# A change to a kernel

A Trainium2 kernel in raw Bass. Each change is traced through the code before it is run; then its result is given, and at the end why.

## The inputs

From the reference program:

~~~python
D_MODEL = 2048
BATCH = 1
SEQ = 512
DEPTH = 1
DEC_BATCH = 8
DEC_SEQ = 4
PAST_LEN = 1024
PAGE_SIZE = 128
N_META = 16
HEAD_DIM = 64
ATTN_WIDTH = D_MODEL // 2
N_HEADS = ATTN_WIDTH // HEAD_DIM
N_KV_HEADS = 2
GROUP = N_HEADS // N_KV_HEADS
KV_WIDTH = N_KV_HEADS * HEAD_DIM
WINDOW = 128
BLOCK = WINDOW
CONV_CH = D_MODEL - ATTN_WIDTH
CONV_WIDTH = 31
MIX_WIDTH = ATTN_WIDTH + CONV_CH
IN_COLS = ATTN_WIDTH + 2 * KV_WIDTH + 2 * CONV_CH
D_FF = 5504
FFN_CONV_WIDTH = 3
LN_EPS = 1e-5
ALPHA = (2 * DEPTH) ** 0.25
BETA = (8 * DEPTH) ** -0.25
kernel_name = 'hymba_conformer_swa_sink_convffn_step'
_drawn_inputs = setup_inputs
def setup_inputs(seed: int = 0) -> dict:
    key = jax.random.key(seed)
    ks = jax.random.split(key, 24)
    def nrm(k, shape, scale):
        return jax.random.normal(k, shape, jnp.float32) * scale
    return {
        'x_prompt': nrm(ks[0], (BATCH, SEQ, D_MODEL), 1.0),
        'x_sample': nrm(ks[1], (DEC_BATCH, DEC_SEQ, D_MODEL), 1.0),
        'state_attn_k': nrm(ks[2], (DEPTH, DEC_BATCH, WINDOW, N_KV_HEADS, HEAD_DIM), 1.0),
        'state_attn_v': nrm(ks[3], (DEPTH, DEC_BATCH, WINDOW, N_KV_HEADS, HEAD_DIM), 1.0),
        'state_conv': nrm(ks[4], (DEPTH, DEC_BATCH, CONV_WIDTH - 1, CONV_CH), 0.5),
        'state_ffn_conv': nrm(ks[5], (DEPTH, DEC_BATCH, FFN_CONV_WIDTH - 1, 2 * D_FF), 1.0),
        'meta_tokens': nrm(ks[6], (N_META, D_MODEL), 1.0),
        'w_in': nrm(ks[7], (DEPTH, D_MODEL, IN_COLS), D_MODEL ** -0.5),
        'b_in': nrm(ks[8], (DEPTH, IN_COLS), 0.02),
        'attn_sinks': nrm(ks[9], (DEPTH, N_HEADS), 1.0),
        'conv_w': nrm(ks[10], (DEPTH, CONV_WIDTH, CONV_CH), CONV_WIDTH ** -0.5),
        'conv_b': nrm(ks[11], (DEPTH, CONV_CH), 0.02),
        'conv_ln_g': 1.0 + nrm(ks[12], (DEPTH, CONV_CH), 0.02),
        'conv_ln_b': nrm(ks[13], (DEPTH, CONV_CH), 0.02),
        'w_out': nrm(ks[14], (DEPTH, MIX_WIDTH, D_MODEL), MIX_WIDTH ** -0.5 * BETA),
        'b_out': nrm(ks[15], (DEPTH, D_MODEL), 0.02),
        'ln1_g': 1.0 + nrm(ks[16], (DEPTH, D_MODEL), 0.02),
        'ln1_b': nrm(ks[17], (DEPTH, D_MODEL), 0.02),
        'ffn_w_up': nrm(ks[18], (DEPTH, D_MODEL, 2 * D_FF), D_MODEL ** -0.5),
        'ffn_conv_w': nrm(ks[19], (DEPTH, FFN_CONV_WIDTH, 2 * D_FF), FFN_CONV_WIDTH ** -0.5),
        'ffn_conv_b': nrm(ks[20], (DEPTH, 2 * D_FF), 0.02),
        'ffn_w_down': nrm(ks[21], (DEPTH, D_FF, D_MODEL), D_FF ** -0.5 * BETA),
        'ln2_g': 1.0 + nrm(ks[22], (DEPTH, D_MODEL), 0.02),
        'ln2_b': nrm(ks[23], (DEPTH, D_MODEL), 0.02),
    }
def setup_inputs(seed=0):
    import zlib
    import numpy as np
    out = dict(_drawn_inputs(seed))
    spreads = {}
    factors = {'b_in': 2.712,
     'attn_sinks': 8.0,
     'conv_b': 6.563,
     'conv_ln_g': 8.0,
     'conv_ln_b': 8.0,
     'b_out': 3.197,
     'ln1_g': 2.787,
     'ln1_b': 2.713,
     'ffn_conv_b': 6.999,
     'ln2_g': 2.828,
     'ln2_b': 2.878}
    for name, (base, spread) in spreads.items():
        noise = np.random.default_rng([zlib.crc32(name.encode()), seed]).standard_normal(out[name].shape)
        drawn = base * np.exp(spread * noise) if base else spread * noise
        out[name] = __import__('jax').numpy.asarray(drawn.astype(out[name].dtype))
    for name, factor in factors.items():
        out[name] = (out[name] * factor).astype(out[name].dtype)
    return out
~~~

## The kernel

This version passes the check below. Parts that the changes do not touch are left out, as marked.

~~~python
from contextlib import ExitStack, contextmanager
import numpy as np
import concourse.bass as bass
from concourse import mybir
F32 = mybir.dt.float32
F32R = mybir.dt.float32r
BF16 = mybir.dt.bfloat16
ALU = mybir.AluOpType
ACT = mybir.ActivationFunctionType
AX = mybir.AxisListType
P = 128
D_MODEL = 2048
# ... lines 13 to 29 left out
KT = D_MODEL // P
# ... lines 31 to 38 left out
FT = D_FF // P
# ... lines 40 to 53 left out
N_PROD = 7
# ... lines 55 to 113 left out
class Steps:
# ... lines 115 to 119 left out
    def wait(self, back=0):
        self.eng.wait_ge(self.sem, self.base + self.n - back)
    @contextmanager
    def loop(self, count, per):
        start = self.base + self.n
        with self.eng.Fori(0, count) as i:
# ... lines 126 to 129 left out
def build(nc, dram):
    ctx = ExitStack()
    with ctx:
# ... lines 133 to 204 left out
        raw_a11 = left("raw_a11", [P, 1024])
        sum_1 = left("sum_1", [P, 1024])
# ... lines 207 to 212 left out
        sum_2 = left("sum_2", [P, 1024])
# ... lines 214 to 305 left out
            return q // 2 + 8 * (q % 2)
        def row_final(q):
            return N_PROD * (LAST8 + q // 2) + 6 + q % 2
        first_half, second_half = slice(W0, W0 + HT), slice(W0 + HT, TOK)
        half_cols = (first_half, second_half)
        def acc_of(m):
            return m if m < N_PLAIN else ROW_PAIRS[(m - N_PLAIN) % 3]
        def out_hi(i):
            return w_hi[:, i % 3, :] if i % 3 < 2 else w_hi3[:, :]
        def out_lo(i):
            return w_lo[:, i % 3, :] if i % 3 < 2 else w_lo3[:, :]
        def out_raw(i):
            return stage[:, i % 3, :] if i % 3 < 2 else sum_3[:, :]
        def nth(f, j):
            return f * N_PROD + j + 1 if not (isinstance(f, int) and f < 2) else MADE[f][j]
        def nth_used(f, j):
# ... lines 322 to 327 stand in the diff
            return 7 if block_one(f) else 4
        def row_and_square(m, h):
            square = 2 * KT + m % 4
            return resid[:, m:square + 1:square - m, half_cols[h]]
        def group_rows(g, t, h):
            return resid[:, 2 * g + 8 * t:2 * g + 8 * t + 2, half_cols[h]]
        def group_comb(j, g, b):
            return comb[:, POS[j], 2 * g:2 * g + 2, b, :]
        def group_sum(j, g):
            return comb_sum[j][:, 2 * g:2 * g + 2, 1, :]
        def twice(b):
            return bank(b).unsqueeze(1).broadcast_to([P, 2, HT])
        def prod_comb(j, k, b):
            return comb[:, POS[j], k, b, :]
        def sem(name):
            return ctx.enter_context(nc.semaphore(name))
# ... lines 344 to 363 left out
        a11_in, s1_in, s3_in, a12_in, a22_in = sem("a11_in"), sem("s1_in"), sem("s3_in"), sem("a12_in"), sem("a22_in")
        s1_summed, s3_summed, s2_made, s4_made, s2_loaded, s2_first, s4_first = sem("s1_summed"), sem("s3_summed"), sem("s2_made"), sem("s4_made"), sem("s2_loaded"), sem("s2_first"), sem("s4_first")
        up_hi, up_lo, up_used = sem("up_hi"), sem("up_lo"), sem("up_used")
# ... lines 367 to 388 left out
        def _(sp):
# ... lines 390 to 407 left out
            sp.wait_ge(v_ready, 1)
            sp.dma_start(dram["o_pv"], vT[:, KCOLS - N_SAMPLE - WINDOW:KCOLS - N_SAMPLE]).then_inc(stored, 16)
            sp.dma_start(dram["o_sv_new"], vT[:, KCOLS - N_SAMPLE:KCOLS]).then_inc(stored, 16)
            sp.wait_ge(att_loaded, 64)
            sp.dma_start(dram["o_sk_old"], k_hist[:, :, DEC_T:WINDOW]).then_inc(stored, 16)
            sp.dma_start(dram["o_sv_old"], v_hist[DEC_T:WINDOW, :, :]).then_inc(stored, 16)
            with sp.Fori(0, (OUT_A - 10) // 2) as i:
                for s in range(2):
                    load_half(i * 2 + (10 + s), s, ws[bass.ds(i * 2 + (10 + s), 1)].rearrange("a p c -> (a p) c"))
            def load_out(i):
                if i < 2:
                    sp.wait_ge(lo_ready, OUT_A - 1 + i)
                elif i >= 3:
                    sp.wait_ge(lo_ready, OUT_A + i - 2)
                src = ws[OUT_A + i % KT] if i < N_OUT else dram["w_up"][i - N_OUT]
                sp.dma_start(out_raw(i), src).then_inc(out_in[i % 3], 16)
# ... lines 424 to 430 stand in the diff
                sp.dma_start(sum_3[:, :], quarter(f, 0)).then_inc(s3_in, 16)
            def load_a12(f):
                sp.dma_start(raw_a12[:, :], quarter(f, 1)).then_inc(a12_in, 16)
            def load_a22(f):
                sp.dma_start(raw_a22[:, :], quarter(f, 3)).then_inc(a22_in, 16)
            def spill(f, p):
# ... lines 437 to 451 stand in the diff
                load_a22(f + 1)
            for i in range(N_PASS):
                if i == 2:
                    sp.wait_ge(ln_out, CT)
                if i == KT + 4:
                    sp.wait_ge(attn_out, KT)
                    sp.dma_start(sum_2[:, :], dram["w_up"][2]).then_inc(s2_loaded, 16)
                    load_s1(0)
                load_out(i)
                if i == 3:
                    sp.wait_ge(half_used, OUT_A)
                    load_a11(1)
                    sp.dma_start(early_a12[:, :], quarter(1, 1)).then_inc(x_loaded[0], 16)
            sp.wait_ge(up_lo, nth(0, 0))
            load_s3(0)
            def spill_rows(k, done):
                sp.wait_ge(x1_ready, KT + 4 * (k // 2) + 4)
                sp.dma_start(dram["x1_spill"][:, k::8, :], resid[:, k:KT:8, D0:]).then_inc(done, 16)
            for k in range(4):
                spill_rows(k, x1_early)
            sp.wait_ge(x1_early, 64)
            sp.wait_ge(t_made, 8)
            load_a22(0)
            for k in range(4, 6):
                spill_rows(k, x1_spilled)
            sp.wait_ge(up_lo, nth(0, 2))
            load_s1(1)
            for k in range(6, 8):
                spill_rows(k, x1_spilled)
            sp.wait_ge(up_lo, nth(0, 3))
# ... lines 482 to 492 stand in the diff
                up_loads(f, (f - 1) % 3)
            def load_first(d):
                sp.dma_start(first_raw[d % 3][:, :], dram["w_first"][M_FIRST[d]]).then_inc(out_in[d % 3], 16)
            def load_pair(p):
                t1 = F_TILES + 2 * PAIRS * (p // PAIRS) + p % PAIRS
                dst = (tails[:, 4 * (p % 2):4 * (p % 2) + 2, PAIRS * P:PAIRS * P + HD],
                       pieces[:, :, :] if p % 2 else tails[:, 2:4, PAIRS * P:PAIRS * P + HD])
                if p >= 2:
                    for j in (0, 4, 6, 5):
                        sp.wait_ge(item_lo[j], p - 1)
                for t, d in zip((t1, t1 + PAIRS), dst):
                    sp.dma_start(d, halves(dram["act_spill"][t])).then_inc(pair_in[p % 2], 16)
            def quarter_down(b, q):
                c, i = b // 8, b % 8
                return dram["w_down"][(c * 8 + i) * 4 + q]
            def load_d_a11(b):
                sp.dma_start(d_a11[:, :], quarter_down(b, 0)).then_inc(a11_in, 16)
            def load_d_a12(b):
                sp.dma_start(d_a12[:, :], quarter_down(b, 1)).then_inc(a12_in, 16)
            def load_d_a22(b):
                sp.dma_start(d_a22[:, :], quarter_down(b, 3)).then_inc(a22_in, 16)
            def load_d_s1(b):
                sp.dma_start(d_s1[b % 2][:, :], quarter_down(b, 2)).then_inc(s1_ins[b % 2], 16)
# ... lines 516 to 522 stand in the diff
            sp.wait_ge(up_lo, last + 4)
# ... lines 524 to 530 stand in the diff
            sp.wait_ge(up_lo, last + 6)
            load_d_a22(0)
            for d in range(3, N_FIRST):
                sp.wait_ge(up_lo, N_UP + d - 2)
                load_first(d)
                if d == 4:
                    sp.wait_ge(up_used, N_UP)
                    sp.wait_ge(act_spilled, 16 * (FT - 2))
                    load_pair(0)
                    load_pair(1)
                if d == 8:
                    spill(FT - 1, (FT - 1) % 3)
                    for a in range(2):
                        sp.wait_ge(saved[a], FT)
                    sp.dma_start(dram["o_sf"], f_state[:, :, :, :]).then_inc(states_out, 16)
                    sp.dma_start(dram["o_pf"], f_last[:, :, :, :]).then_inc(states_out, 16)
                if d in (9, 11, 13):
                    load_pair(2 + (d - 9) // 2)
# ... lines 549 to 566 stand in the diff
                    load_d_s3(b + 2)
                if c + 1 < CHUNKS and i == 0:
                    load_pair(PAIRS * (c + 1))
                    load_pair(PAIRS * (c + 1) + 1)
                if c + 1 < CHUNKS and i == 4:
                    load_pair(PAIRS * (c + 1) + 3)
                if b + 1 < N_BLOCKS:
                    sp.wait_ge(up_lo, nth_down(b, 6))
                    load_d_a22(b + 1)
# ... lines 576 to 582 stand in the diff
                    load_pair(PAIRS * (c + 1) + 4)
            for a, b in zip(Y_PARTS, Y_PARTS[1:]):
                sp.wait_ge(y_ready, b)
                sp.dma_start(dram["yT"][:, a:b, :], resid[:, a:b, D0:]).then_inc(stored, 16)
            sp.wait_ge(stored, 16 * (6 + len(Y_PARTS) - 1))
        @block.tensor
        def _(pe):
            def half(n, slot, a, rhs_hi, rhs_lo, cut, k0=0, nk=8, first=True, last=True, ready=None):
                pe.wait_ge(lo_ready, n + 1)
                for k in range(nk):
                    if ready is not None:
                        ready(k)
                    t, w = k0 + k, slice(k * P, (k + 1) * P)
                    terms = [(w_hi, rhs_hi), (w_hi, rhs_lo), (w_lo, rhs_hi)]
                    for q, (wt, x) in enumerate(terms):
                        for h, (c0, c1) in enumerate(cut):
                            mm = pe.matmul(acc[:, a, h, 0:c1 - c0], wt[:, slot, w], x[:, t, c0:c1],
# ... lines 600 to 673 left out
            def head_step(j, n, even, first=False, last=False):
# ... lines 675 to 682 left out
                else:
                    if not (isinstance(j, int) and j == 1):
# ... lines 685 to 722 left out
            with pe.Fori(0, (QT - 4) // 2) as i:
# ... lines 724 to 833 left out
            def early_product(f, j, hi, lo):
                pe.wait_ge(up_lo, nth(f, j))
# ... lines 836 to 838 left out
            def up_product(f, j, n, made=None):
                pe.wait_ge(up_lo, nth(f, j))
# ... lines 841 to 845 left out
            def up_block(f, n):
                if not block_one(f):
                    pe.wait_ge(c11_made, f)
                    up_product(f, 0, n)
                pe.wait_ge(c21_made, f)
                up_product(f, 1, n + 1)
                pe.wait_ge(c12_made, f)
                up_product(f, 2, n + 2)
                up_rest(f, n, early=block_one(f))
# ... lines 855 to 876 left out
            up_block(1, N_PROD)
            with pe.Fori(0, (FT - 4) // 3) as i:
                for b in range(3):
                    up_block(i * 3 + (2 + b), N_PROD * (2 + b))
            for f in range(FT - 2, FT):
                up_block(f, N_PROD * f)
            def first_free(d):
                if d >= 4:
                    pe.wait_ge(f_out, d - 3)
                elif d == 0:
                    pe.wait_ge(c11_made, FT)
                    pe.wait_ge(c21_made, FT)
                elif d == 1:
                    pe.wait_ge(c12_made, FT)
            def first_tile(d):
                n = N_UP + d
                pe.wait_ge(up_lo, n + 1)
# ... lines 894 to 917 left out
            def down_product(b, s):
                n, j, c = DOWN0 + N_PROD * b + s, ORD[s], b // 8
                a = d_bank(b, s)
                pe.wait_ge(up_lo, n + 1)
# ... lines 922 to 951 left out
        def _(act):
# ... lines 953 to 1019 left out
            def conv_squares(j):
                act.wait_ge(centred, j + 1)
                if not (isinstance(j, int) and j == 0):
# ... lines 1023 to 1025 left out
            def head_step(j, n, even, first=False, last=False):
# ... lines 1027 to 1034 left out
                if not first:
                    attn_part(j - 1)
                    if not (isinstance(j, int) and j == 1):
# ... lines 1038 to 1070 left out
            with act.Fori(0, (QT - 4) // 2) as i:
# ... lines 1072 to 1148 left out
            def early_weight_top(k):
                if k:
                    act.wait_ge(x_loaded[0], 32)
                else:
                    act.wait_ge(a11_in, 16)
                act.activation(early_hi[k][:, :], (raw_a11, early_a12)[k][:, :], ACT.Copy).then_inc(up_hi, 1)
# ... lines 1155 to 1162 left out
                if i == KT + 2:
                    row_mean(0)
                if i == KT + 3:
                    row_dev(0)
            for i in range(2):
                row_square(N_OUT - 2 + i)
                if N_OUT + i - KT - 6 in ROWS_AT:
                    first_rows(ROWS_AT.index(N_OUT + i - KT - 6))
            def square(q):
                act.wait_ge(down_added, row_final(q))
                if q >= 2:
                    act.wait_ge(sq_summed, max(1, q - 2))
                act.activation(sq2[:, q % 2, D0:], resid[:, last_row(q), D0:], ACT.Square).then_inc(squared, 1)
            def up_hi_of(n, src):
                act.activation(whi(n), src[:, :], ACT.Copy).then_inc(up_hi, 1)
            def slot_free(f, j):
# ... lines 1179 to 1191 stand in the diff
            def hi_s3(f, n):
# ... lines 1193 to 1209 stand in the diff
            act.wait_ge(up_used, 1)
            act.activation(p_one[:, :], bank(4), ACT.Copy).then_inc(p1_copied, 1)
            hi_s2(0, 1)
            act.wait_ge(up_used, nth_used(1, 0))
            act.activation(first_product(1), bank(c11_bank(1)), ACT.Copy).then_inc(p1_copied, 1)
            def second_rows(g):
                act.wait_ge(row_scaled, KT + 2 * g + 2)
                for t in range(2):
                    for k in (2 * g, 2 * g + 1):
                        x1_tile(1, k + 8 * t)
            def group_top(j, g, src):
                act.activation(group_comb(j, g, 0), src, ACT.Copy).then_inc(comb_hi, 1)
            def sum_top(j, g):
                act.wait_ge(t_made, 4 * g + T_AT[j])
                group_top(j, g, group_sum(j, g))
            second_rows(0)
            second_rows(1)
            act.wait_ge(up_lo, nth(0, 4))
# ... lines 1228 to 1247 left out
            def tap0(f, a):
                act.wait_ge(hist_in[a], f + 1)
                if not (isinstance(f, int) and f == 0):
# ... lines 1251 to 1264 left out
            def up_first(f, n):
                slot_free(f, 2)
                hi_s1(f, n + 2)
                tap0_up(f - 1)
                if not block_one(f):
                    act.wait_ge(up_used, f * N_PROD + 1)
                    act.activation(p_one[:, :], bank(4), ACT.Copy).then_inc(p1_copied, 1)
                hi_s3(f, n + 3)
                tap0_gate(f - 1)
                if not block_one(f):
                    slot_free(f, 4)
                    hi_a12(f, n + 4)
                silu(f - 1)
                slot_free(f, 5)
                hi_a22(f, n + 5)
                slot_free(f, 6)
                hi_s4(f, n + 6)
                act.wait_ge(up_used, nth_used(f, 4))
                act.wait_ge(taps_done[0], f)
                act.activation(hbuf[:, 0, 0:H_FIRST], bank(c11_bank(f), U0 - W0), ACT.Copy).then_inc(c11_made, 1)
            def up_next(f, n):
                if not (isinstance(f, int) and f == 0):
                    hi_a11(f + 1, n + 7)
                    slot_free(f, 8)
                else:
                    act.wait_ge(up_used, nth_used(0, 5))
                hi_s2(f + 1, n + 8)
            act.wait_ge(x1_early, 64)
            act.wait_ge(x1_spilled, 64)
            act.wait_ge(comb_ready, ALL_COMB)
            act.activation(hbuf[:, 0, 0:H_FIRST], bank(4, U0 - W0), ACT.Copy).then_inc(c11_made, 1)
# ... lines 1296 to 1302 stand in the diff
            for f in range(FT - 2, FT - 1):
                up_first(f, N_PROD * f)
                up_next(f, N_PROD * f)
            def weight_top(n, src):
                act.activation(whi(n)[:, 0:src.shape[-1]], src, ACT.Copy).then_inc(up_hi, 1)
            def first_top(d):
                act.wait_ge(up_used, N_UP + d - 2)
                act.wait_ge(out_in[d % 3], (len(range(d % 3, N_PASS, 3)) + d // 3 + 1) * 16)
                weight_top(N_UP + d, first_raw[d % 3][:, :])
            def down_top(b, s):
                n = DOWN0 + N_PROD * b + s
                act.wait_ge(up_used, n - 2)
                if s == 0:
# ... lines 1316 to 1325 stand in the diff
                    weight_top(n, d_s1[b % 2][:, :])
                elif s == 4:
# ... lines 1328 to 1334 stand in the diff
                    weight_top(n, d_a22[:, :])
            def top_after(b, s):
                if s + 2 < N_PROD:
                    down_top(b, s + 2)
                elif b + 1 < N_BLOCKS:
                    down_top(b + 1, s + 2 - N_PROD)
            def first_act_top(a):
                act.wait_ge(f_in, 16 * F_TILES)
                act.wait_ge(up_used, last + 1)
                act.activation(f_hi[:, a, 0:D_TOK], f_raw[:, a, 0:D_TOK], ACT.Copy).then_inc(f_hi_made, 1)
            def first_row_out(d):
                act.wait_ge(up_used, N_UP + d + 1)
                if d == 0:
                    act.wait_ge(c12_made, FT)
                    act.wait_ge(c22_made, FT)
                    act.wait_ge(up_lo, N_UP)
# ... lines 1351 to 1362 left out
            def early_top(p, k):
                if k in (5, 6, 7):
                    raw_top((0, 4, 6)[k - 5], p)
                elif 1 <= k <= 4:
# ... lines 1367 to 1454 left out
        def _(dve):
# ... lines 1456 to 1474 left out
            def taps(j, k0, k1):
                for k in range(k0, k1):
# ... lines 1477 to 1481 left out
                    elif k == 1:
# ... lines 1483 to 1491 left out
            def sample_conv(j):
                dve.wait_ge(hist_loaded, j * 16 + 16)
                if not (isinstance(j, int) and j == 0):
# ... lines 1495 to 1680 left out
            def prep_out(i):
# ... lines 1682 to 1685 left out
                dve.tensor_tensor(out_lo(i), out_raw(i), out_hi(i).bitcast(F32), ALU.subtract).then_inc(lo_ready if i < N_OUT else up_lo, 1)
            def early_low(k):
                dve.wait_ge(up_hi, k + 1)
                dve.tensor_tensor(early_lo[k][:, :], (raw_a11, early_a12)[k][:, :], early_hi[k][:, :].bitcast(F32),
                                  ALU.subtract).then_inc(up_lo, 1)
# ... lines 1691 to 1726 left out
            for m in range(KT):
# ... lines 1728 to 1731 left out
                elif m >= KT - 2:
# ... lines 1733 to 1750 left out
                    row_variance(0)
                if i == KT + 4:
                    row_inverse(0)
                if i - KT - 5 in ROWS_AT:
                    first_scale(ROWS_AT.index(i - KT - 5))
                if i - KT - 7 in ROWS_AT:
                    first_low(ROWS_AT.index(i - KT - 7))
            row_add(N_OUT - 1)
            for k in range(8):
                if ROWS_AT[k] + KT + 7 >= N_OUT:
                    first_low(k)
            def up_lo_of(n, src):
                dve.tensor_tensor(wlo(n), src[:, :], whi(n).bitcast(F32), ALU.subtract).then_inc(up_lo, 1)
            def low(f, j, n, src):
                dve.wait_ge(up_hi, nth(f, j))
                up_lo_of(n + j, src)
# ... lines 1767 to 1776 stand in the diff
            row_variance(1)
            def centre(g):
                for t in range(2):
                    r = group_rows(g, t, 1)
                    dve.tensor_tensor(r, r, twice(2), ALU.subtract).then_inc(row_off, 1)
            def stretch(g):
                dve.wait_ge(row_rstd, 3)
                for t in range(2):
                    r = group_rows(g, t, 1)
                    dve.wait_ge(row_off, KT + 2 * g + t + 1)
                    dve.tensor_tensor(r, r, twice(3), ALU.mult).then_inc(row_scaled, 1)
            def sums_of(g):
                b11, b12, b21, b22 = group_rows(g, 0, 0), group_rows(g, 0, 1), group_rows(g, 1, 0), group_rows(g, 1, 1)
                t_of = {j: group_sum(j, g) for j in (1, 2, 3, 5)}
                if g == 2:
                    dve.wait_ge(up_used, nth_used(1, 4))
# ... lines 1793 to 1809 left out
            low(0, 1, 0, sum_2)
# ... lines 1811 to 1819 left out
            low(0, 2, 0, sum_1)
# ... lines 1821 to 1827 left out
            def c12(f):
                dve.wait_ge(up_used, nth_used(f, 6))
                dve.wait_ge(u2_made, f + 1)
                if not (isinstance(f, int) and f == 0):
# ... lines 1832 to 1836 left out
            def c22(f):
                dve.wait_ge(u3_made, f + 1)
                if not (isinstance(f, int) and f == 0):
# ... lines 1840 to 1861 left out
                    dve.scalar_tensor_tensor(out=tbuf[:, a, :], in0=hbuf[:, a, k:k + H_OUT], scalar=pcol("ffn_w", f * 6 + (3 * a + k)),
                                             in1=tbuf[:, a, :], op0=ALU.mult, op1=ALU.add).then_inc(tap1_done[a] if k == 1 else taps_done[a], 1)
            def gated(f, p):
                dve.wait_ge(silu_done, f + 1)
                dve.wait_ge(taps_done[1], f + 1)
                if not (isinstance(f, int) and f < 3):
                    dve.wait_ge(act_spilled, f * 16 - 32)
                dve.tensor_tensor(prod_f[:, p, 0:SEQ], tbuf[:, 0, 0:SEQ], tbuf[:, 1, 0:SEQ], ALU.mult)
                v = [bass.AP(tensor=tbuf, offset=a * H_OUT + H_PROMPT, ap=[[2 * H_OUT, P], [H_SEQ, DEC_B], [1, DEC_T]]) for a in range(2)]
                dve.tensor_tensor(seqs(prod_f[:, p, SEQ:D_TOK]), v[0], v[1], ALU.mult).then_inc(prod_done, 1)
            def up_block(f, n, p, last=False):
                c12(f - 1)
                low(f, 2, n, sum_1)
                taps(f - 1, 1)
                low(f, 3, n, sum_3)
                taps(f - 1, 0)
# ... lines 1878 to 1891 stand in the diff
            for g in range(GROUPS):
                lows_of(2, g)
            low(0, 3, 0, sum_3)
            dve.wait_ge(x1_early, 64)
            u2(0)
            for g in range(GROUPS):
                lows_of(3, g)
            low(0, 5, 0, raw_a22)
            for g in range(GROUPS):
                lows_of(5, g)
            u3(0)
            dve.wait_ge(x1_spilled, 64)
            c22(0)
# ... lines 1905 to 1913 stand in the diff
            with dve.Fori(0, (FT - 7) // 3) as i:
                for b in range(3):
                    up_block(i * 3 + (4 + b), N_PROD * (4 + b), b)
            for f in range(FT - 3, FT - 1):
                up_block(f, N_PROD * f, (f - 1) % 3)
            def weight_low(n, src):
                dve.wait_ge(up_hi, n + 1)
                cols = src.shape[-1]
                dve.tensor_tensor(wlo(n)[:, 0:cols], src, whi(n)[:, 0:cols].bitcast(F32), ALU.subtract).then_inc(up_lo, 1)
            def first_act_low(a):
                dve.wait_ge(f_hi_made, a + 1)
                dve.tensor_tensor(f_lo[:, a, 0:D_TOK], f_raw[:, a, 0:D_TOK], f_hi[:, a, 0:D_TOK].bitcast(F32), ALU.subtract).then_inc(f_lo_made, 1)
            def first_low_of(d):
                weight_low(N_UP + d, first_raw[d % 3][:, :])
            def down_low(b, s):
                weight_low(DOWN0 + N_PROD * b + s, (d_a11, d_a12, d_s2, d_s1[b % 2], d_s3[b % 2], d_s2, d_a22)[s][:, :])
            def low_after(b, s):
                if s + 2 < N_PROD:
                    down_low(b, s + 2)
                elif b + 1 < N_BLOCKS:
                    down_low(b + 1, s + 2 - N_PROD)
            def make_d_s2(b):
                dve.wait_ge(s1_sums[b % 2], nth_sum(b))
                dve.wait_ge(a11_in, 16 * (FT + b))
                if b:
# ... lines 1939 to 1945 stand in the diff
                dve.wait_ge(pair_in[p % 2], p // 2 * 32 + 32)
                dve.wait_ge(up_used, item_free(2, p))
                dve.tensor_tensor(item_sum(2, p), temp(p, 0), temp(p, 1), ALU.subtract).then_inc(t_sum[2], 1)
            def t_three(p):
                dve.wait_ge(pair_in[p % 2], p // 2 * 32 + 32)
                dve.wait_ge(up_used, item_free(3, p))
                dve.tensor_tensor(item_sum(3, p), temp(p, 3), temp(p, 1), ALU.subtract).then_inc(t_sum[3], 1)
            def t_two(p):
                dve.wait_ge(t_sum[2], p + 1)
                dve.wait_ge(up_used, item_free(1, p))
                dve.scalar_tensor_tensor(out=item_sum(1, p), in0=item_sum(2, p), scalar=-1.0, in1=temp(p, 3), op0=ALU.mult,
                                         op1=ALU.subtract).then_inc(t_sum[1], 1)
            def t_four(p):
                dve.wait_ge(t_sum[1], p + 1)
                dve.wait_ge(t_sum[3], p + 1)
                dve.scalar_tensor_tensor(out=temp(p, 1), in0=item_sum(1, p), scalar=-1.0, in1=temp(p, 2), op0=ALU.mult,
# ... lines 1962 to 1968 left out
            def early_pair(p, k):
                if k == 0:
                    t_one(p)
                elif k == 1:
                    t_three(p)
                elif k == 2:
                    t_two(p)
                elif k == 3:
# ... lines 1977 to 2038 left out
            up_block(FT - 1, N_PROD * (FT - 1), (FT - 2) % 3, last=True)
# ... lines 2040 to 2074 left out
            for b in range(N_BLOCKS):
                for s in range(N_PROD):
                    if s:
                        add_product(b, s - 1)
                    elif b:
# ... lines 2080 to 2129 left out
        def _(pool):
# ... lines 2131 to 2163 left out
            def conv_squares(j):
                pool.wait_ge(squared, j + 1)
                if not (isinstance(j, int) and j == 0):
                    pool.wait_ge(conv_sq_added, j)
                pool.tensor_tensor(conv_sq[:, W0:], conv_sq[:, W0:], conv_square[:, W0:], ALU.add).then_inc(conv_sq_added, 1)
            def conv_sums(j):
                pool.wait_ge(centred, j + 1)
                if not (isinstance(j, int) and j == 0):
# ... lines 2172 to 2174 left out
            def head_step(j, last=False):
                copy_q(j)
                if not (isinstance(j, int) and j == 1):
# ... lines 2178 to 2198 left out
                head_step(i + 3)
            head_step(QT - 1, last=True)
            pool.wait_ge(stat_used, 1)
            for k in range(CT):
                mean_away(0, k)
            pool.wait_ge(states_stored, 32 * QT)
            pool.wait_ge(conv_sq_added, CT)
            def row_sums(i):
                m, h = i % KT, i // KT
                pool.wait_ge(row_squared, i + 1)
                if i:
                    pool.wait_ge(row_summed, i)
                total = ln_sq1[:, :, half_cols[h]]
                pool.tensor_tensor(total, total, row_and_square(m, h), ALU.add).then_inc(row_summed, 1)
            pool.wait_ge(var_ready, 1)
            st.did(pool.memset(ln_sq1[:, :, :], 0.0))
# ... lines 2215 to 2228 stand in the diff
            def quarter(f, q):
                return dram["w_up"][bass.ds(f * 4 + q, 1)].rearrange("a p c -> (a p) c")
            def sum_s1(f):
                pool.wait_ge(s1_in, f * 16 + 16)
                pool.dma_start(sum_1[:, :], quarter(f, 3), accum_op=ALU.add).then_inc(s1_summed, 16)
            def sum_s3(f):
                pool.wait_ge(s3_in, f * 16 + 16)
                pool.dma_start(sum_3[:, :], quarter(f, 2), accum_op=ALU.add).then_inc(s3_summed, 16)
            def seq(a):
                return hbuf[:, a, H_PROMPT:H_COLS].rearrange("p (s t) -> p s t", s=DEC_B)
            def kept(f, a):
                return f_state[:, bass.ds(f, 1), a, :].rearrange("p a (s t) -> p (a s) t", t=2)
            def history(f, a):
                if not (isinstance(f, int) and f == 0):
                    pool.wait_ge(taps_done[a], f)
                pool.tensor_copy(seq(a)[:, :, 0:2], kept(f, a)).then_inc(hist_in[a], 1)
            def save(f, a, made):
                pool.wait_ge(made, f + 1)
# ... lines 2247 to 2253 stand in the diff
                history(f, 0)
                sum_s3(f + 1)
                save(f, 1, c22_made)
            def load_first_act(a):
                pool.dma_start(f_raw[:, a, 0:D_TOK], dram["act_spill"][a]).then_inc(f_in, 16)
            def sum_d_s1(b):
                pool.wait_ge(s1_ins[b % 2], nth_sum(b))
                pool.dma_start(d_s1[b % 2][:, :], dram["w_down"][b * 4 + 3], accum_op=ALU.add).then_inc(s1_sums[b % 2], 16)
            def sum_d_s3(b):
                pool.wait_ge(s3_ins[b % 2], nth_sum(b))
                pool.dma_start(d_s3[b % 2][:, :], dram["w_down"][b * 4 + 2], accum_op=ALU.add).then_inc(s3_sums[b % 2], 16)
            def add_x1(i):
                pool.wait_ge(down_added, N_PROD * (i + 1))
                if i:
                    pool.wait_ge(x1_added, 16 * i)
                pool.dma_start(resid[:, i:KT:8, D0:], dram["x1_spill"][:, i::8, :], accum_op=ALU.add).then_inc(x1_added, 16)
            def add_shift(i):
                pool.wait_ge(down_added, N_PROD * (LAST8 - 7 + i))
                if i:
                    pool.wait_ge(down_shifted, 16 * i)
                else:
                    pool.wait_ge(shift_ready, 3)
                pool.dma_start(resid[:, i:KT:8, D0:], neg_shift[:, :].unsqueeze(1).broadcast_to([P, 2, D_TOK]),
                               accum_op=ALU.add).then_inc(down_shifted, 16)
            pool.wait_ge(up_lo, nth(0, 1))
            pool.dma_start(sum_2[:, :], dram["w_up"][1], accum_op=ALU.add).then_inc(s4_first, 16)
            sum_s1(1)
            sum_s3(1)
            pool.wait_ge(x1_early, 64)
            pool.wait_ge(x1_spilled, 64)
            pool.wait_ge(comb_ready, ALL_COMB)
            pool.dma_start(f_state[:, :, :, :], dram["ffn_hist"]).then_inc(fst_loaded, 16)
            pool.wait_ge(fst_loaded, 16)
# ... lines 2287 to 2293 stand in the diff
            history(f, 1)
            pool.wait_ge(act_spilled, 16 * F_TILES)
            pool.wait_ge(up_used, N_PROD * f + 2)
            for a in range(F_TILES):
                load_first_act(a)
            history(f, 0)
            sum_d_s1(0)
            sum_d_s3(0)
            save(f, 1, c22_made)
            save(f, 0, c12_made)
            sum_d_s1(1)
            sum_d_s3(1)
            for b in range(N_BLOCKS):
                if 1 <= b <= 8:
                    add_x1(b - 1)
                if b + 2 < N_BLOCKS:
# ... lines 2310 to 2324 left out
def layouts(x_prompt, x_sample, state_attn_k, state_attn_v, state_conv, state_ffn_conv, meta_tokens, w_in, b_in,
# ... lines 2326 to 2344 left out
    arrays["w_up"] = np.concatenate([up_g, up_u], axis=1).reshape(4 * FT, P, 1024)
# ... lines 2346 to 2393 left out
    dram = {n: nc.dram_tensor(n, a.shape, mybir.dt.from_np(a.dtype), kind="ExternalInput").ap() for n, a in arrays.items()}
    for n, shape in _OUTS.items():
        dram[n] = nc.dram_tensor(n, shape, F32, kind="ExternalOutput").ap()
# ... lines 2397 to 2412 left out
~~~

## The check

Each version is built for the chip and then run in the instruction-level simulator with its race detector on. The run must end, and the outputs must be finite and agree with the reference within bounds. A version can fail by a data race, a semaphore race, a deadlock, NaN or inf, wrong values, a read of memory that it has not written, or a refusal by the build. The simulator fills memory that was never written with NaN and refuses most reads of bytes that still belong to an earlier tile.

## Change 1, to the kernel above

~~~diff
--- before.py
+++ after.py
@@ -322,6 +322,12 @@
             return f * N_PROD + j + 1 if not (isinstance(f, int) and f < 2) else USED[f][j]
         def block_one(f):
             return isinstance(f, int) and f == 1
+        def is_block(f, n):
+            return isinstance(f, int) and f == n
+        def a11_buf(f):
+            return sum_2 if is_block(f, 2) else raw_a11
+        def s2_buf(f):
+            return raw_a11 if is_block(f, 1) else sum_2
         def first_product(f):
             return p_one1[:, :] if block_one(f) else p_one[:, :]
         def c11_bank(f):
@@ -424,7 +430,7 @@
             def quarter(f, q):
                 return dram["w_up"][bass.ds(f * 4 + q, 1)].rearrange("a p c -> (a p) c")
             def load_a11(f):
-                sp.dma_start(raw_a11[:, :], quarter(f, 0)).then_inc(a11_in, 16)
+                sp.dma_start(a11_buf(f)[:, :], quarter(f, 0)).then_inc(a11_in, 16)
             def load_s1(f):
                 sp.dma_start(sum_1[:, :], quarter(f, 2)).then_inc(s1_in, 16)
             def load_s3(f):
@@ -437,15 +443,21 @@
                 sp.wait_ge(prod_done, f + 1)
                 sp.dma_start(dram["act_spill"][bass.ds(f, 1)].rearrange("a p t -> (a p) t"), prod_f[:, p, :]).then_inc(act_spilled, 16)
             def up_loads(f, p):
-                sp.wait_ge(s2_made, f)
-                sp.wait_ge(up_lo, nth(f, 0))
+                if is_block(f, 1) or is_block(f, 2):
+                    sp.wait_ge(up_lo, nth(f - 1, 6))
+                else:
+                    sp.wait_ge(s2_made, f - 1)
+                    sp.wait_ge(up_lo, nth(f, 0))
                 load_a11(f + 1)
+                if is_block(f, 2):
+                    sp.wait_ge(s2_made, 1)
                 sp.wait_ge(up_lo, nth(f, 2))
                 load_s1(f + 1)
                 sp.wait_ge(up_lo, nth(f, 3))
                 load_s3(f + 1)
                 sp.wait_ge(up_lo, nth(f, 4))
-                sp.wait_ge(s4_made, f)
+                if not (is_block(f, 1) or is_block(f, 2)):
+                    sp.wait_ge(s4_made, f - 2)
                 load_a12(f + 1)
                 spill(f - 1, p)
                 sp.wait_ge(up_lo, nth(f, 5))
@@ -482,11 +494,11 @@
             load_s3(1)
             sp.wait_ge(x1_spilled, 64)
             sp.wait_ge(t_made, 16)
-            load_a12(1)
             sp.wait_ge(up_lo, nth(0, 5))
             load_a22(1)
-            up_loads(1, 0)
-            with sp.Fori(0, (FT - 4) // 3) as i:
+            for f in range(1, 5):
+                up_loads(f, (f - 1) % 3)
+            with sp.Fori(1, (FT - 4) // 3) as i:
                 for b in range(3):
                     up_loads(i * 3 + (2 + b), (1 + b) % 3)
             for f in range(FT - 2, FT - 1):
@@ -516,7 +528,7 @@
             def load_d_s3(b):
                 sp.dma_start(d_s3[b % 2][:, :], quarter_down(b, 0)).then_inc(s3_ins[b % 2], 16)
             last = N_PROD * (FT - 1)
-            sp.wait_ge(s2_made, FT - 1)
+            sp.wait_ge(s2_made, FT - 2)
             sp.wait_ge(up_lo, last + 3)
             load_d_a11(0)
             load_d_s1(0)
@@ -524,7 +536,7 @@
             load_d_s3(0)
             for d in range(3):
                 load_first(d)
-            sp.wait_ge(s4_made, FT - 1)
+            sp.wait_ge(s4_made, FT - 3)
             sp.wait_ge(up_lo, last + 5)
             load_d_a12(0)
             spill(FT - 2, (FT - 2) % 3)
@@ -549,18 +561,18 @@
             sp.wait_ge(up_lo, DOWN0)
             load_d_s1(1)
             load_d_s3(1)
-            sp.wait_ge(s2_made, FT)
+            sp.wait_ge(s2_made, FT - 1)
             sp.wait_ge(up_lo, nth_down(0, 0))
             load_d_a11(1)
             sp.wait_ge(act_spilled, 16 * FT)
             for b in range(N_BLOCKS):
                 c, i = b // 8, b % 8
                 if b + 1 < N_BLOCKS:
-                    sp.wait_ge(s4_made, FT + b)
+                    sp.wait_ge(s4_made, FT - 2 + b)
                     sp.wait_ge(up_lo, nth_down(b, 1))
                     load_d_a12(b + 1)
                 if b + 2 < N_BLOCKS:
-                    sp.wait_ge(s2_made, FT + b)
+                    sp.wait_ge(s2_made, FT - 1 + b)
                     sp.wait_ge(up_lo, nth_down(b, 3))
                     load_d_s1(b + 2)
                     sp.wait_ge(up_lo, nth_down(b, 4))
@@ -576,7 +588,7 @@
                 if c + 1 < CHUNKS and i == 2:
                     load_pair(PAIRS * (c + 1) + 2)
                 if b + 2 < N_BLOCKS:
-                    sp.wait_ge(s2_made, FT + b + 1)
+                    sp.wait_ge(s2_made, FT + b)
                     sp.wait_ge(up_lo, nth_down(b + 1, 0))
                     load_d_a11(b + 2)
                 if c + 1 < CHUNKS and i == 5:
@@ -1179,13 +1191,15 @@
                 act.wait_ge(up_used, f * N_PROD + (j - 2) if not (isinstance(f, int) and f < 2) else nth_used(1, j - 3) if j > 2 else nth_used(0, 6))
             def hi_a11(f, n):
                 act.wait_ge(a11_in, f * 16)
-                up_hi_of(n, raw_a11)
+                up_hi_of(n, a11_buf(f))
             def hi_s2(f, n):
                 if isinstance(f, int) and f == 0:
+                    act.wait_ge(s2_first, 64)
+                elif is_block(f, 1):
                     act.wait_ge(s2_first, 32)
                 else:
-                    act.wait_ge(s2_made, f)
-                up_hi_of(n, sum_2)
+                    act.wait_ge(s2_made, f - 1)
+                up_hi_of(n, s2_buf(f))
             def hi_s1(f, n):
                 act.wait_ge(s1_summed, f * 16 + 16)
                 up_hi_of(n, sum_1)
@@ -1193,17 +1207,17 @@
                 act.wait_ge(s3_summed, f * 16 + 16)
                 up_hi_of(n, sum_3)
             def hi_a12(f, n):
-                act.wait_ge(a12_in, f * 16)
+                act.wait_ge(a12_in, (f - 1) * 16)
                 up_hi_of(n, raw_a12)
             def hi_a22(f, n):
                 act.wait_ge(a22_in, f * 16 + 16)
                 up_hi_of(n, raw_a22)
             def hi_s4(f, n):
-                if isinstance(f, int) and f == 0:
-                    act.wait_ge(s4_first, 16)
+                if isinstance(f, int) and f < 3:
+                    act.wait_ge(s4_first, 16 * f + 16)
                 else:
-                    act.wait_ge(s4_made, f)
-                up_hi_of(n, sum_2)
+                    act.wait_ge(s4_made, f - 2)
+                up_hi_of(n, s2_buf(f))
             row_mean(1)
             row_dev(1)
             act.wait_ge(half_used, UP0)
@@ -1296,7 +1310,10 @@
             up_next(0, 0)
             up_first(1, N_PROD)
             up_next(1, N_PROD)
-            with act.Fori(0, (FT - 4) // 3) as i:
+            for f in range(2, 5):
+                up_first(f, N_PROD * f)
+                up_next(f, N_PROD * f)
+            with act.Fori(1, (FT - 4) // 3) as i:
                 for b in range(3):
                     up_first(i * 3 + (2 + b), N_PROD * (2 + b))
                     up_next(i * 3 + (2 + b), N_PROD * (2 + b))
@@ -1316,10 +1333,10 @@
                     act.wait_ge(a11_in, 16 * (FT + b))
                     weight_top(n, d_a11[:, :])
                 elif s == 1:
-                    act.wait_ge(a12_in, 16 * (FT + b))
+                    act.wait_ge(a12_in, 16 * (FT - 1 + b))
                     weight_top(n, d_a12[:, :])
                 elif s == 2:
-                    act.wait_ge(s2_made, FT + b)
+                    act.wait_ge(s2_made, FT - 1 + b)
                     weight_top(n, d_s2[:, :])
                 elif s == 3:
                     act.wait_ge(s1_sums[b % 2], nth_sum(b))
@@ -1328,7 +1345,7 @@
                     act.wait_ge(s3_sums[b % 2], nth_sum(b))
                     weight_top(n, d_s3[b % 2][:, :])
                 elif s == 5:
-                    act.wait_ge(s4_made, FT + b)
+                    act.wait_ge(s4_made, FT - 2 + b)
                     weight_top(n, d_s2[:, :])
                 else:
                     act.wait_ge(a22_in, 16 * (FT + b + 1))
@@ -1767,10 +1784,10 @@
             def make_s2(f):
                 dve.wait_ge(s1_summed, f * 16 + 16)
                 dve.wait_ge(a11_in, f * 16)
-                dve.wait_ge(up_lo, nth(f - 1, 6))
-                dve.tensor_tensor(sum_2[:, :], sum_1[:, :], raw_a11[:, :], ALU.add).then_inc(s2_made, 1)
+                dve.wait_ge(up_lo, nth(f, 0) if is_block(f, 2) else nth(f - 1, 6))
+                dve.tensor_tensor(sum_2[:, :], sum_1[:, :], a11_buf(f)[:, :], ALU.add).then_inc(s2_made, 1)
             def make_s4(f):
-                dve.wait_ge(a12_in, f * 16)
+                dve.wait_ge(a12_in, (f - 1) * 16)
                 dve.wait_ge(up_lo, nth(f, 1))
                 dve.tensor_tensor(sum_2[:, :], sum_2[:, :], raw_a12[:, :], ALU.add).then_inc(s4_made, 1)
             dve.wait_ge(row_added, 2 * KT)
@@ -1878,14 +1895,15 @@
                 u2(f)
                 if not block_one(f):
                     low(f, 4, n, raw_a12)
-                make_s4(f)
+                if not (is_block(f, 1) or is_block(f, 2)):
+                    make_s4(f)
                 low(f, 5, n, raw_a22)
                 gated(f - 1, p)
                 u3(f)
                 c22(f)
-                low(f, 6, n, sum_2)
+                low(f, 6, n, s2_buf(f))
                 if not last:
-                    low(f + 1, 0, n + 7, raw_a11)
+                    low(f + 1, 0, n + 7, a11_buf(f + 1))
                     make_s2(f + 1)
                     c21(f)
                     low(f + 1, 1, n + 7, sum_2)
@@ -1905,9 +1923,8 @@
             low(0, 6, 0, sum_2)
             for g in range(GROUPS):
                 lows_of(6, g)
-            make_s2(1)
             c21(0)
-            low(1, 1, N_PROD, sum_2)
+            low(1, 1, N_PROD, s2_buf(1))
             up_block(1, N_PROD, 0)
             up_block(2, 2 * N_PROD, 1)
             up_block(3, 3 * N_PROD, 2)
@@ -1939,7 +1956,7 @@
                     dve.wait_ge(up_lo, nth_down(b - 1, 5))
                 dve.tensor_tensor(d_s2[:, :], d_s1[b % 2][:, :], d_a11[:, :], ALU.add).then_inc(s2_made, 1)
             def make_d_s4(b):
-                dve.wait_ge(a12_in, 16 * (FT + b))
+                dve.wait_ge(a12_in, 16 * (FT - 1 + b))
                 dve.wait_ge(up_lo, nth_down(b, 2))
                 dve.tensor_tensor(d_s2[:, :], d_s2[:, :], d_a12[:, :], ALU.add).then_inc(s4_made, 1)
             def t_one(p):
@@ -2215,14 +2232,21 @@
             st.wait()
             for i in range(KT + SUMMED):
                 row_sums(i)
+                if i == 13:
+                    pool.wait_ge(up_lo, nth(1, 0))
+                    pool.dma_start(raw_a11[:, :], dram["w_up"][4 + 2], accum_op=ALU.add).then_inc(s2_first, 16)
+                if i == KT:
+                    pool.wait_ge(s2_first, 16)
+                    pool.dma_start(raw_a11[:, :], dram["w_up"][4 + 3], accum_op=ALU.add).then_inc(s2_first, 16)
                 if i == KT + 4:
                     pool.wait_ge(s2_loaded, 16)
+                    pool.wait_ge(s2_first, 32)
                     pool.dma_start(sum_2[:, :], dram["w_up"][3], accum_op=ALU.add).then_inc(s2_first, 16)
                 if i == KT + 6:
                     pool.wait_ge(s1_in, 16)
                     pool.dma_start(sum_1[:, :], dram["w_up"][3], accum_op=ALU.add).then_inc(s1_summed, 16)
                 if i == KT + 9:
-                    pool.wait_ge(s2_first, 16)
+                    pool.wait_ge(s2_first, 48)
                     pool.dma_start(sum_2[:, :], dram["w_up"][0], accum_op=ALU.add).then_inc(s2_first, 16)
             pool.wait_ge(s3_in, 16)
             pool.dma_start(sum_3[:, :], dram["w_up"][2], accum_op=ALU.add).then_inc(s3_summed, 16)
@@ -2247,7 +2271,13 @@
                 pool.wait_ge(hist_in[a], f + 1)
                 pool.tensor_copy(f_last[:, bass.ds(f, 1), a, :].rearrange("p a t -> p (a t)"), hbuf[:, a, H_PROMPT - 2:H_PROMPT])
                 pool.tensor_copy(kept(f, a), seq(a)[:, :, H_SEQ - 2:H_SEQ]).then_inc(saved[a], 1)
+            def sum_s4(f):
+                pool.wait_ge(up_lo, nth(f, 1))
+                pool.wait_ge(s4_first, 16 * f)
+                pool.dma_start(s2_buf(f)[:, :], quarter(f, 1), accum_op=ALU.add).then_inc(s4_first, 16)
             def up_block(f):
+                if is_block(f, 1) or is_block(f, 2):
+                    sum_s4(f)
                 save(f - 1, 0, c12_made)
                 history(f, 1)
                 sum_s1(f + 1)
@@ -2287,7 +2317,9 @@
             history(0, 1)
             history(0, 0)
             save(0, 1, c22_made)
-            with pool.Fori(1, FT - 1) as f:
+            for f in range(1, 3):
+                up_block(f)
+            with pool.Fori(3, FT - 1) as f:
                 up_block(f)
             f = FT - 1
             save(f - 1, 0, c12_made)
~~~

### Trace

1. The hunks in order.
- Helpers `is_block`, `a11_buf` (`sum_2` for block 2, else `raw_a11`) and `s2_buf` (`raw_a11` for block 1, else `sum_2`).
- SP `load_a11` writes `a11_buf(f)`.
- SP `up_loads` gets new waits. `load_a12(1)` is removed, blocks 1 to 4 are unrolled, and the loop starts at 1.
- SP tail: waits on `s2_made` drop by 1 and on `s4_made` by 2.
- ACT: `hi_a11`, `hi_s2`, `hi_a12` and `hi_s4` change buffers and counts. Blocks 2 to 4 are unrolled, and `down_top` counts shift.
- DVE: `make_s2(1)`, `make_s4(1)` and `make_s4(2)` disappear. `low` sources and `make_d_s4` change.
- Pool: two accumulating DMAs into `raw_a11` at i 13 and KT. `s2_first` thresholds move, `sum_s4` is added, and blocks 1 and 2 are unrolled.

2. Values for block 1. `raw_a11` holds quarter 0, `w_up[4]`, from `load_a11(1)`. Pool adds `w_up[6]` and `w_up[7]`, giving q0+q2+q3. The old form was `sum_1` (q2+q3) plus `raw_a11`. `sum_s4(1)` then adds q1, as `make_s4` did with `raw_a12`. The same sums result, with only fp32 rounding order changed.

3. Does the first accumulate overtake readers of plain a11(1)? Its readers are `early_weight_top(0)` and `early_low(0)`, and the latter increments `up_lo`. Pool does `pool.wait_ge(up_lo, nth(1, 0))` first. DVE waited on `up_hi`, which ACT raised after `a11_in` reached 16. Both readers and the load are therefore ordered before the DMA.

4. Do the accumulates race each other? The Trainium skill's DMA page warns that an accumulate reads, then writes later, so each must wait for the earlier semaphore. `s2_first` goes 16 (i=13), then `wait 16` at i=KT and 32. At KT+4 there is `wait 32` and 48, and at KT+9 `wait 48` and 64. Only one DMA is in flight on this semaphore at any time. ACT's 32 for block 1 therefore means both `raw_a11` additions have landed, and 64 for block 0 means both `sum_2` additions have. No threshold can be filled by a partial later DMA.

5. Can the wait at i=13 stall for ever? Pool stops summing rows until the first early low part exists. SP issues `load_a11(1)` at pass 3, before the late passes. The places of `early_weight_top(0)` and `early_low(0)` in the ACT and DVE pass loops are left out. The square ring `2 * KT + m % 4` would let rows run only a few further. No printed line shows the early conversion waiting on row 14 or later, so no cycle is established, but this is a residual risk.

6. Block 1, s2 conversion. `hi_s2(1)` waits `s2_first` 32 and reads `raw_a11`; `low(1, 1, N_PROD, s2_buf(1))` waits for that `up_hi`. `sum_s4(1)` waits `up_lo` at `nth(1, 1)` and `s4_first` 16, then issues, leading to 32. `hi_s4(1)` waits 16*1+16 = 32 and `low(1, 6)` follows it. Both readers of s2 are finished before the write, and both readers of s4 start after it.

7. Block 2's a11 goes to `sum_2`. Is `sum_2` free? `up_loads(1)` waits `nth(0, 6)`, the low part of s4(0), which is its last reader now that `make_s2(1)` is gone. ACT's read precedes it by `up_hi`, and Pool's q1 accumulate precedes that by `s4_first` 16. `a11_in` reaches 32, which `hi_a11(2)` and `make_s2(2)` wait for.

8. `make_s2(2)` writes `sum_2` in place from `sum_1` and `sum_2`, the same elements at the same addresses. It waits `nth(2, 0)` = 15, so the plain a11 reads are finished. It increments `s2_made` to 1, and `hi_s2(2)` waits 2-1 = 1. `sum_s4(2)` waits `nth(2, 1)` = 16 and `s4_first` 32, giving 48; `hi_s4(2)` waits 48. `make_s2(3)` overwrites `sum_2` after `nth(2, 6)` = 21. These handovers hold.

9. `load_a11(3)` targets `raw_a11` in `up_loads(2)`. The line waits `nth(1, 6)`, the low part of s4(1), after the q1 DMA. `load_s1(3)` needs `make_s2(2)` to have read `sum_1`: `sp.wait_ge(s2_made, 1)` stands before it. For `load_s1(2)` there is no `make_s2(1)` any longer, and `nth(1, 2)` covers the only readers.

10. `raw_a12`: does removing `load_a12(1)` leave a reader without data? Block 1 takes its a12 product from `early_a12`, and `make_s4(1)` is gone. `load_a12(2)` gives `a12_in` 16, matching (2-1)*16. Its predecessors `x1_spilled` 64 and `t_made` 16 still stand earlier on SP. `load_a12(3)` after `nth(2, 4)` is safe because `make_s4(2)` is gone. `make_s4(3)` waits 32 and yields `s4_made` 1, matching f-2 in `hi_s4(3)` and in `up_loads(3)`.

11. Does Pool's `sum_s4` at the head of `up_block` make a cycle? For f=1 it needs `low(1, 1)`, which DVE runs before `up_block(1)` and thus before `c12(0)`. Pool's next step, `save(0, 0, c12_made)`, needs that `c12(0)` in any case. For f=2 it needs `low(2, 1)`, at the end of DVE `up_block(1)`. That requires `sum_s1(2)`, which Pool issued in its block 1. `save(1, 0, c12_made)` waits for `c12(1)`, which is later on DVE. The added wait therefore asks for nothing later than the wait already behind it.

12. Loops, FT = 43. SP and ACT unroll 2, 3, 4, then `Fori(1, 13)` covers 5 to 40, and 41 follows. Middle trip i=6, b=0: f=20, `s2_made` 19 = `make_s2(20)`, `s4_made` 18 = `make_s4(20)`. Spill phase at f=4 is 0, and in the loop b=2 gives (1+2)%3 = 0. Pool runs 1, 2, then 3 to 41. DVE's loop begins at f=4, so its special cases are all Python integers.

13. Tail counts. `s2_made` after blocks 2 to 42 is 41 = FT-2; `make_d_s2(0)` makes 42 = FT-1. `s4_made` after 3 to 42 is 40 = FT-3; `make_d_s4(0)` makes FT-2. `a12_in` after `load_a12(42)` is 41*16, and `load_d_a12(0)` makes 42*16 = 16*(FT-1). `a11_in` still gets 42 loads before `load_d_a11(0)`, giving 16*FT. In the down loop, b waits `s4_made` FT-2+b, `s2_made` FT-1+b and, for the next, FT+b. Each equals the number of sums made through that block.

14. Legality. The new accumulates are issued from Pool, where the skill's DMA page places accumulating DMAs, and go DRAM to SBUF in fp32 with [P, 1024] on each side. No new buffer is allocated, and the altered DVE operands are SBUF tensors of the same shape.

15. Forecast: no fault is found in the printed lines. The riskiest new access is the q1 accumulate into `raw_a11`, closed by `pool.wait_ge(up_lo, nth(f, 1))` before it and `act.wait_ge(s4_first, 16 * f + 16)` after it. The remaining doubt is a hang at Pool's i=13 wait if the hidden early conversion sits late. A pass is expected.

Verdict before the run: it passes the check (chance of passing: 83 in 100).

### Result

The version failed with a semaphore race.

~~~text
SemaphoreRace: SP (I-333) increments semaphore 177:a11_in from 32 to 48 and is not ordered after Activation (I-11898)'s wait for it >= 32, which can be met by SP (I-321) (incremented it to 32) and also by this update: on hardware the wait may pass after either.
~~~

## Trying a fix

SP I-333's step from 32 to 48 is the third increment of `a11_in`: `load_a11(3)`, issued by `up_loads(2)`. Activation I-11898, waiting for 32, is by that count `hi_a11(2)`; I-321 is `load_a11(2)`. The change replaced the wait on `nth(2, 0)`, which followed that conversion, by `sp.wait_ge(up_lo, nth(f - 1, 6))`. At `nth(1, 6)` the bytes of `raw_a11` are free, but block 2's a11 may still be landing in `sum_2`, so early engine completions of the third load can fill the count to 32. SP must know that the second load has landed, or that the conversion's wait has passed. Restoring `nth(2, 0)` would undo the early load; a wait on `a11_in` for `f * 16` supplies the first order and serves `make_s2(2)` too.

~~~diff
--- before.py
+++ after.py
@@ -445,4 +445,5 @@
             def up_loads(f, p):
                 if is_block(f, 1) or is_block(f, 2):
+                    sp.wait_ge(a11_in, f * 16)
                     sp.wait_ge(up_lo, nth(f - 1, 6))
                 else:
~~~

Every part of the increment to 48 now follows the full count of 32, so neither `hi_a11(2)` nor `make_s2(2)` can be met by the third load. The new waits ask only for loads that SP has already issued, so they add no cycle. `a12_in`, `s2_first` and `s4_first` already have ordered updates. The remaining risk is a second race, perhaps in the left-out lines, that this message hid. Chance of passing: 88 in 100.

The patched version passed the check.

The run confirms that waiting on `a11_in` before the load closes the race; the patched version was not run on a chip. It cures the fault. Block 1's wait for 16 repeats an existing order. It gives up overlap of blocks 2's and 3's a11 loads. "Restoring `nth(2, 0)` would undo the early load" is too strong: without the former `s2_made` wait, that load could still precede `make_s2(2)`. Restoring it would also mend the race, since `nth(2, 0)` follows the wait of `hi_a11(2)`.

## Why change 1 failed

The rule comes from the message and from the Trainium skill's DMA page: with two DMAs in flight on one semaphore, the later one's engine completions can fill the count. Before the change `up_loads(2)` had two guards, `s2_made` at 2 and `up_lo` at `nth(2, 0)`, each raised only after a wait on `a11_in` for 32 had passed. The change left neither before `load_a11(3)`, so a chip could pass the wait for 32 with part of `sum_2` still stale; not run.

The trace in hindsight. Step 9 went wrong. For `load_a11(3)` it accepted `nth(1, 6)` because `raw_a11` was free, and never asked whether the count of `load_a11(2)` was complete or its wait passed. Step 7 likewise matched 32 to its waiters by value, assuming that only `load_a11(2)` could supply it. Step 4 had applied exactly this test to `s2_first`.

The printed order shows the gap: `hi_s4(f, n + 6)` stands in `up_first`, while `hi_a11(f + 1, n + 7)` stands in the following `up_next`. The low part of number 6 therefore proves nothing about the next a11 wait.

The possible hang in step 5 concerned the i=13 wait, which the patched version keeps; it passed there. The tail counts of step 13 recount correctly.

To carry over. When a DMA load is moved earlier because its destination buffer is free, and some wait on its completion semaphore counts the earlier load without the new one, check separately that the earlier load is known to have landed before the new load is issued, by a wait of the issuing engine itself or by a chain from a waiter that has passed the previous value; a different destination buffer does not separate the counts.
